# A change to a kernel

A Trainium2 kernel in raw Bass for eight cores. Each change is traced through the code before it is run; then its result is given, and at the end why.

## The inputs

From the reference program:

~~~python
D_MODEL = 1024
BATCH = 8
SEQ = 2048
DEPTH = 1
MIX_WIDTH = D_MODEL
CONV_WIDTH = MIX_WIDTH // 2
CONV_K = 3
RET_WIDTH = MIX_WIDTH - CONV_WIDTH
RET_HEADS = 4
RET_HEAD_DIM = RET_WIDTH // RET_HEADS
RET_CHUNK = 128
ROPE_BASE = 10000.0
N_IN_COLS = 3 * CONV_WIDTH + 4 * RET_WIDTH
D_FF = -(-8 * D_MODEL // (3 * 256)) * 256
DN_ALPHA = float((2 * DEPTH) ** 0.25)
DN_BETA = float((8 * DEPTH) ** -0.25)
LN_EPS = 1e-5
N_MOD = 6
def setup_inputs(seed: int = 0) -> dict:
    key = jax.random.key(seed)
    ks = jax.random.split(key, 16)
    d = D_MODEL
    f32 = jnp.float32
    x = jax.random.normal(ks[0], (BATCH, SEQ, d), f32)
    c = jax.random.normal(ks[1], (BATCH, d), f32)
    ada_w = jax.random.normal(ks[2], (DEPTH, d, N_MOD * d), f32) * d ** -0.5
    ada_b = jax.random.normal(ks[3], (DEPTH, N_MOD * d), f32) * 0.01
    w_in = jax.random.normal(ks[4], (DEPTH, d, N_IN_COLS), f32) * d ** -0.5
    v_lo = 3 * CONV_WIDTH + 2 * RET_WIDTH
    w_in = w_in.at[:, :, v_lo:v_lo + RET_WIDTH].multiply(DN_BETA)
    conv_w = jax.random.normal(ks[5], (DEPTH, CONV_K, CONV_WIDTH), f32) * CONV_K ** -0.5
    w_out = jax.random.normal(ks[6], (DEPTH, MIX_WIDTH, d), f32) * MIX_WIDTH ** -0.5 * DN_BETA
    ln1_g = 1.0 + 0.01 * jax.random.normal(ks[7], (DEPTH, d), f32)
    ln1_b = 0.01 * jax.random.normal(ks[8], (DEPTH, d), f32)
    w_gate = jax.random.normal(ks[9], (DEPTH, d, D_FF), f32) * d ** -0.5
    w_up = jax.random.normal(ks[10], (DEPTH, d, D_FF), f32) * d ** -0.5
    w_down = jax.random.normal(ks[11], (DEPTH, D_FF, d), f32) * D_FF ** -0.5 * DN_BETA
    ln2_g = 1.0 + 0.01 * jax.random.normal(ks[12], (DEPTH, d), f32)
    ln2_b = 0.01 * jax.random.normal(ks[13], (DEPTH, d), f32)
    return {"x": x, "c": c, "ada_w": ada_w, "ada_b": ada_b, "w_in": w_in,
            "conv_w": conv_w, "w_out": w_out, "ln1_g": ln1_g, "ln1_b": ln1_b,
            "w_gate": w_gate, "w_up": w_up, "w_down": w_down,
            "ln2_g": ln2_g, "ln2_b": ln2_b}
~~~

## The kernel

This version passes the check below. Parts that the changes do not touch are left out, as marked.

~~~python
import contextlib
import numpy as np
import ml_dtypes
import concourse.bass as bass
import concourse.mybir as mybir
from concourse.bass_utils import run_bass_kernel_spmd
F32 = mybir.dt.float32
BF16 = mybir.dt.bfloat16
U8 = mybir.dt.uint8
AF = mybir.ActivationFunctionType
ALU = mybir.AluOpType
D = 1024
# ... lines 13 to 23 left out
NIT = 18
class Arena:
# ... lines 26 to 29 left out
    def alloc(self, shape_free, dtype, at=None):
        n = int(np.prod(shape_free)) * {F32: 4, BF16: 2, U8: 1}[dtype]
        if at is None:
# ... lines 33 to 36 left out
        if len(shape_free) > 1:
            names = " ".join("d%d" % i for i in range(len(shape_free)))
            ap = ap.rearrange("p (%s) -> p %s" % (names, names), **{"d%d" % i: int(v) for i, v in enumerate(shape_free)})
        return ap
def fillers():
    F = {n: [[], [], [], []] for n in range(NIT)}
    def x(tb, lo, hi):
        return [("x", 8 * tb + dc) for dc in range(lo, hi)]
    def conv(i):
        return [("c1", i), ("c2", i), ("c3", i)]
    def ada(j):
        return [("ada", j)]
    def out(m):
        return [("out", m, 0), ("out", m, 1)]
    def h2(tb, lo, hi):
        return [("h2", 8 * tb + dc) for dc in range(lo, hi)]
    F[0][0] = conv(4)
    c = conv(5)
# ... lines 55 to 61 stand in the diff
    F[7][3] += x(3, 0, 2)
    F[8] = [x(3, 2, 4), x(3, 4, 6), x(3, 6, 8) + ada(7), [("c1", 12)]]
    F[9] = [[("c2", 12)], [("c1", 13)], [("c3", 12)], [("c2", 13)]]
    F[10] = [[("c1", 14)], [("c3", 13)], [("c2", 14)], [("c1", 15)]]
    F[11] = [[("c3", 14)], [], [("c2", 15)], [("c3", 15)]]
    for n in (12, 13, 14):
        a, b = out(2 * n - 24), out(2 * n - 23)
        F[n] = [[a[0]], [a[1]], [b[0]], [b[1]]]
    a, b = out(6), out(7)
    F[15] = [h2(0, 0, 2), h2(0, 2, 4), [a[0]], [a[1]] + h2(0, 4, 5) + [b[0]] + h2(0, 5, 6) + [b[1]]]
    a, b, c, d = out(8), out(9), out(10), out(11)
# ... lines 73 to 78 stand in the diff
    def gu(gi, fi, b, li=None):
        nonlocal k
        P.append(("gu", k, len(loads) - 1 if li is None else li, gi, fi, b, 0))
        k += 1
    for fi in range(3):
        loads.append((0, fi))
        gu(0, fi, 0)
    for fi in range(3):
        gu(0, fi, 1, fi)
        P.append(("aff", fi))
        P.append(("out", 12 + fi))
    extra = {3: [("out", 15), ("h2", 2, 0)], 4: [("h2", 2, 1), ("h2", 2, 2)], 5: [("h2", 2, 3), ("norm", 15)],
             6: [("h2", 3, 0), ("h2", 3, 1)], 7: [("h2", 3, 2), ("h2", 3, 3)]}
    for fi in range(3, 8):
        loads.append((0, fi))
        gu(0, fi, 0)
        gu(0, fi, 1)
        P.append(("aff", fi))
        P.extend(extra[fi])
    for fi in range(8):
        loads.append((0, fi))
        gu(0, fi, 2)
        P.append(("fold", fi))
        gu(0, fi, 3)
        P.append(("aff", 8 + fi))
    P.extend(("dn", 0, n) for n in range(16))
    for fi in range(7):
        loads.append((1, fi))
        for b in range(4):
            gu(1, fi, b)
            if b == 1:
                P.append(("fold", 8 + fi))
    P.extend(("dn", 1, n) for n in range(16))
    for fi in range(7):
        loads.append((2, fi))
        gu(2, fi, 0)
        P.append(("fold", 15 + fi))
        gu(2, fi, 1)
    for fi in range(7):
        loads.append((2, fi))
        gu(2, fi, 2)
        P.append(("dn", 2, fi))
    P.append(("dn", 2, 7))
    for part in (1, 2):
        for fi in range(7):
            P.append(("gu", k, len(loads) - 7 + fi, 2, fi, 3, part))
            k += 1
            if part == 1 and fi % 2 == 0:
                P.append(("dn", 2, 8 + fi // 2))
            if part == 2 and fi in (2, 5):
                P.append(("dn", 2, 12 + fi // 3))
    P.extend(("dn", 2, n) for n in range(14, 16))
    return P, loads
PART = {0: slice(0, 512), 1: slice(0, 256), 2: slice(256, 512)}
def build(S):
    NT = S // 128
# ... lines 135 to 143 left out
    adabg_d = din("ada_bg", [2, D])
# ... lines 145 to 162 left out
    adaw_v = adaw_d.rearrange("(kc p) n -> p kc n", p=128)
    win_v = win_d.rearrange("(kc p) n -> p kc n", p=128)
    wg_v = wg_d.rearrange("(kc p) n -> p kc n", p=128)
    wu_v = wu_d.rearrange("(kc p) n -> p kc n", p=128)
# ... lines 167 to 188 left out
    G_m = A.alloc([D], F32)
    G_f = A.alloc([D], F32)
# ... lines 191 to 236 left out
    h2T = [A.alloc([8, 512], BF16, at=X0 + 8192 * i if i < 2 else K0 + 8192 * (i - 1)) for i in range(NB)]
    xn3 = [A.alloc([D], F32, at=at) for at in (K0 + 24576, K0 + 28672, H0, H0 + 4096)]
    wgu.append(A.alloc([2, 8, 128], BF16, at=K0 + 32768))
    NW = 4
    wgu += [A.alloc([2, 8, 128], BF16, at=X0 + 4096 * i) for i in range(3)]
    adab = [A.alloc([8, 1024], BF16, at=at) for at in (Y0 + 8192, Y0 - 16384)]
    adal = [A.alloc([8, 512], BF16, at=at) for at in (G0, Y0 - 8192)]
    Cs4 = [A.alloc([512], F32, at=Y0 - 16384 + 2048 * i) for i in range(3)] + [Cs]
    yv4 = [A.alloc([512], F32, at=Y0 - 10240 + 2048 * i) for i in range(3)] + [yv]
    ub4 = [A.alloc([514], F32, at=at) for at in (Y0 - 4096, Y0 + 8192, Y0 + 8192 + 2112)] + [ubuf]
    qk_t = [A.alloc([1024], BF16, at=Y0 + 16384 + 2048 * i) for i in range(4)] + [qk_tm[n % 2] for n in range(4, NT)]
    v_t = [A.alloc([512], BF16, at=G0 + 8192 + 1024 * i) for i in range(4)] + [v_tm[n % 2] for n in range(4, NT)]
    sg_t = [A.alloc([512], F32, at=Y0 + 24576 + 2048 * i) for i in range(4)] + [sg[n % 2] for n in range(4, NT)]
# ... lines 250 to 256 stand in the diff
        "act_sc act_h act_v act_sg act_yT act_cs act_qkT act_u16 act_rn act_x1 act_h2 act_si act_x2 "
        "dve_z dve_mod dve_h dve_ada dve_m2 dve_rb dve_u dve_pm dve_yv dve_yc dve_bn dve_mv dve_u32a "
        "dve_res dve_bn1 dve_mv1 dve_nmr1 dve_lng dve_lnb dve_a dve_dn dve_bn2 dve_mv2 dve_lng2 dve_last "
        "pl_c pl_ve pl_rstd pl_nmr pl_qk pl_yret pl_u32 pl_wout pl_ve1 pl_rstd1 pl_wd pl_ve2 pl_rstd2 pl_lnb2"
    ).split()
    with contextlib.ExitStack() as st:
        s = {k: st.enter_context(nc.semaphore(k)) for k in names}
        d_ada = [s["d_ada%d" % i] for i in range(4)]
        d_win = [s["d_win%d" % i] for i in range(7)]
        d_rope = [s["d_rope%d" % i] for i in range(2)]
        d_xt = [s["d_xt%d" % i] for i in range(2)]
        d_wgu = [s["d_wgu%d" % i] for i in range(NW + 3)]
        d_wd = [s["d_wd%d" % i] for i in range(2)]
        d_out = [s["d_out%d" % i] for i in range(4)]
# ... lines 271 to 279 stand in the diff
        AUXL = list(AUX)
        load_last = [max(k for k in range(len(GU)) if GU[k][0] == i) for i in range(len(LOADS))]
        load_first = [min(k for k in range(len(GU)) if GU[k][0] == i) for i in range(len(LOADS))]
        a_done = {(gi, b, t): max(k for k in range(len(GU)) if GU[k][1] == gi and GU[k][3] == b and PART[GU[k][4]].start <= 128 * t) + 1
                  for gi in range(3) for b in range(4) for t in range(4)}
        def wslot(li):
            return li % NW if li < len(LOADS) - 3 else NW + li - (len(LOADS) - 3)
        def wcount(li):
            return 32 * (li // NW + 1 if li < len(LOADS) - 3 else 1)
        def pair(p):
            return 4 if AUX[p] % 2 == 0 else 6
        @block.tensor
        def _(e):
            def mod_columns(w, bk, col):
                for j in range(4):
                    for kc in range(8):
                        ins = e.matmul(ps[bk][:, col + j:col + j + 1], lhsT=w[:, kc, j * 128:(j + 1) * 128],
                                       rhs=sc_bf[:, kc:kc + 1], start=(kc == 0), stop=(kc == 7))
                ins.then_inc(s["pe_ada"], 1)
            def x_group(dc, bk):
                for t in range(4):
                    ins = e.transpose(ps[bk][:, t * 128:(t + 1) * 128], xblk[:, t, dc * 128:(dc + 1) * 128], identf)
                ins.then_inc(s["pe_x"], 1)
# ... lines 303 to 308 stand in the diff
            def proj_tok(n, j0, done):
                tb, t = divmod(n, 4)
                for kc in range(8):
                    for j in (j0, j0 + 1):
                        ins = e.matmul(ps[j], lhsT=hT[tb % 2][:, kc, t * 128:(t + 1) * 128], rhs=win[:, 3 + j, kc, :],
                                       start=(kc == 0), stop=(kc == 7))
                        if kc == 7:
                            ins.then_inc(done, 1)
            def proj_first(t, j, bk):
                for kc in range(8):
                    ins = e.matmul(ps[bk], lhsT=hT[0][:, kc, t * 128:(t + 1) * 128], rhs=win[:, 3 + j, kc, :],
                                   start=(kc == 0), stop=(kc == 7))
                return ins
            e.wait_ge(s["d_idf"], 16)
            e.wait_ge(s["d_x"], 64)
            for dc in range(7):
                x_group(dc, dc + 1)
            e.wait_ge(s["act_sc"], 1)
            for i, blk in enumerate(ADA_FIRST):
# ... lines 328 to 332 left out
            e.wait_ge(s["act_h"], 4)
            e.wait_ge(s["dve_h"], 4)
# ... lines 335 to 339 left out
                proj_conv(1, cc, 4 + cc).then_inc(s["pe_c2"], 1)
            e.wait_ge(d_win[2], 16)
            for cc in range(4):
                e.wait_ge(s["act_cs"], cc + 1)
                proj_conv(2, cc, cc).then_inc(s["pe_c3"], 1)
            e.wait_ge(d_win[3], 16)
            for t in range(4):
                e.wait_ge(s["dve_u"], t + 1)
                proj_first(t, 0, 4 + t).then_inc(s["pe_qk"], 1)
            e.wait_ge(s["d_x"], 128)
            for dc in range(8):
                if dc < 4:
                    e.wait_ge(s["dve_yc"], dc + 1)
# ... lines 353 to 360 stand in the diff
                    e.wait_ge(s["act_cs"], it[1] + 1)
                if it[0] == "c2":
                    e.wait_ge(s["dve_u"], it[1] + 1)
                if it[0] == "c3":
                    e.wait_ge(s["dve_yc"], it[1] + 1)
                if it[0] == "ada":
                    e.wait_ge(s["dve_ada"], it[1] + 1)
                if it[0] == "out":
                    e.wait_ge(s["dve_res"], 2 * it[1] + it[2] + 1)
                if it[0] == "h2":
                    e.wait_ge(s["act_h2"], it[1] + 1)
            def out_half(m, half, bk):
                tb, t = divmod(m, 4)
                for kc in range(8):
                    ins = e.matmul(ps[bk], lhsT=yT[:, tb, kc, t * 128:(t + 1) * 128], rhs=wout[:, kc, half * 512:(half + 1) * 512],
                                   start=(kc == 0), stop=(kc == 7))
                ins.then_inc(s["pe_out"], 1)
            def h2_group(g, bk):
                tb, dc = divmod(g, 8)
                for t in range(4):
                    ins = e.transpose(ps[bk][:, t * 128:(t + 1) * 128], R[tb * 4 + t][:, dc * 128:(dc + 1) * 128], identf)
# ... lines 382 to 388 stand in the diff
                elif it[0] == "ada":
                    j, blk = it[1], ADA_LATER[it[1]]
                    e.wait_ge(d_ada[j % 2], 16 * (j // 2 + 1))
                    if blk in VEC_COL:
                        mod_columns(adal[j % 2], bk, 0)
                    else:
                        e.wait_ge(s["act_sc"], 2)
                        for kc in range(8):
                            ins = e.matmul(ps[bk], lhsT=sc_bc[:, kc, :], rhs=adal[j % 2][:, kc, :], start=(kc == 0), stop=(kc == 7))
# ... lines 398 to 405 stand in the diff
                elif it[0] == "c3":
                    proj_conv(2, it[1], bk).then_inc(s["pe_c3"], 1)
                elif it[0] == "out":
                    e.wait_ge(s["pl_wout"], 8)
                    e.wait_ge(s["dve_yc"], 4 * (it[1] // 4 + 1))
                    e.wait_ge(s["act_yT"], it[1] + 1)
                    out_half(it[1], it[2], bk)
                elif it[0] == "h2":
                    e.wait_ge(s["act_x1"], 4 * (it[1] // 8 + 1))
                    h2_group(it[1], bk)
            def transpose_qk(n):
                e.wait_ge(s["pl_qk"], 2 * n + 2 if n >= 4 else n + 5)
                if n == 0:
                    e.wait_ge(s["d_idb"], 16)
                    e.wait_ge(s["act_v"], 1)
                if n >= 2:
                    e.wait_ge(s["act_yT"], n - 1)
# ... lines 423 to 430 left out
            def state(n):
# ... lines 432 to 434 left out
                else:
                    e.wait_ge(s["act_rn"], 4 * n)
# ... lines 437 to 440 left out
            def transpose_y(n):
                e.wait_ge(s["pl_yret"], n + 1)
                e.wait_ge(s["dve_pm"], min(n + 2, NT))
                if n == NT - 1:
                    e.wait_ge(s["act_yT"], NT - 1)
# ... lines 446 to 448 left out
            def retention(n):
# ... lines 450 to 452 left out
                else:
                    e.wait_ge(s["act_v"], NT)
                    e.wait_ge(s["act_rn"], 4 * n)
                if n > 0:
                    e.wait_ge(s["act_u16"], n)
                for h in range(4):
                    o = ps[6][:, h * 128:(h + 1) * 128]
                    ins = e.matmul(o, lhsT=Pm[:, h, :], rhs=v_t[n][:, h * 128:(h + 1) * 128], start=True, stop=(n == 0))
                    if n > 0:
                        ins = e.matmul(o, lhsT=qkT[:, h, :], rhs=U16[:, h, :], start=False, stop=True)
                ins.then_inc(s["pe_r"], 1)
            def first_gate(lo, hi):
                e.wait_ge(d_win[6], 16)
                for t in range(lo, hi):
                    e.wait_ge(s["dve_rb"], 4 + t + 1)
                    proj_first(t, 3, t).then_inc(s["pe_vg"], 1)
            for it in FILL[0][0]:
                fill(it)
            e.wait_ge(d_win[4], 16)
            for t in range(4):
                proj_first(t, 1, t).then_inc(s["pe_qk"], 1)
            e.wait_ge(d_win[5], 16)
            for t in range(4):
                if t == 2:
                    e.wait_ge(s["dve_u"], 5)
                if t == 3:
                    e.wait_ge(s["dve_yc"], 5)
                proj_first(t, 2, (5, 6, 7, 4)[t]).then_inc(s["pe_vg"], 1)
            for n in range(1, NT):
                before_S, before_qk, before_vg, after = FILL[n]
                transpose_qk(n - 1)
                if n == 1:
                    first_gate(0, 2)
                for it in before_S:
                    fill(it)
                scores(n - 1)
                state(n - 1)
                if n == 1:
                    first_gate(2, 4)
# ... lines 492 to 498 stand in the diff
                    proj_tok(n, 0, s["pe_qk"])
                if n >= 2:
                    transpose_y(n - 2)
                retention(n - 1)
                if n == 1:
                    e.wait_ge(s["act_v"], 4)
                for it in before_vg:
# ... lines 506 to 511 stand in the diff
            def gate_up(k):
                li, gi, fi, b, part = GU[k]
                w, pb, cs = wslot(li), 2 * (k % 2), PART[part]
                ncol = cs.stop - cs.start
                e.wait_ge(d_wgu[w], wcount(li))
                if gi == 0:
                    e.wait_ge(s["act_h2"], 8 * (b + 1))
                if k == 1:
                    e.wait_ge(s["act_sg"], NT)
                if k >= 2:
                    e.wait_ge(s["dve_a"], k - 1)
                for gu in range(2):
                    for kc in range(8):
                        ins = e.matmul(ps[pb + gu][:, 0:ncol], lhsT=wgu[w][:, gu, kc, :], rhs=h2T[b][:, kc, cs],
                                       start=(kc == 0), stop=(kc == 7))
# ... lines 527 to 537 stand in the diff
                if p[0] == "h2":
                    e.wait_ge(s["act_h2"], 8 * p[1] + 2 * p[2] + 2)
                if p[0] == "dn":
                    e.wait_ge(s["dve_dn"], 2 * NT * p[1] + 2 * p[2] + 2)
            def down(gi, n, pb):
                tb, t = divmod(n, 4)
                ng = FF_GROUPS[gi][1] - FF_GROUPS[gi][0]
                e.wait_ge(s["dve_a"], a_done[gi, tb, t])
                e.wait_ge(s["pl_wd"], FF_GROUPS[gi][1])
                for half in range(2):
                    for fi in range(ng):
                        ins = e.matmul(ps[pb + half], lhsT=aT[:, tb, fi, t * 128:(t + 1) * 128],
                                       rhs=wd_s[:, fi, half * 512:(half + 1) * 512], start=(fi == 0), stop=(fi == ng - 1))
# ... lines 551 to 573 left out
            for p in P[3:]:
                if p in AUX:
                    pair_free(AUX[p])
                if p[0] == "gu":
                    gate_up(p[1])
                elif p[0] == "out":
                    e.wait_ge(s["act_yT"], p[1] + 1)
                    out_half(p[1], 0, pair(p))
                    out_half(p[1], 1, pair(p) + 1)
                elif p[0] == "h2":
# ... lines 584 to 586 left out
                elif p[0] == "dn":
                    down(p[1], p[2], pair(p))
        @block.scalar
        def _(e):
            e.wait_ge(s["d_c"], 16)
            e.activation(out=sc_bf, in_=c_s, func=AF.Silu).then_inc(s["act_sc"], 1)
            e.activation(out=sc_bc, in_=c_s.unsqueeze(2).to_broadcast([128, 8, 128]), func=AF.Silu).then_inc(s["act_sc"], 1)
            def h_evac(g, bk):
                tb, dc = divmod(g, 8)
                e.wait_ge(s["pe_x"], g + 1)
                e.activation(out=hT[tb % 2][:, dc, :], in_=ps[bk], func=AF.Identity,
                             bias=modT[:, dc:dc + 1], scale=modT[:, 8 + dc:9 + dc]).then_inc(s["act_h"], 1)
            e.wait_ge(s["dve_mod"], 2)
            for dc in range(4):
                h_evac(dc, dc + 1)
            for cc in range(4):
                e.wait_ge(s["pe_c1"], cc + 1)
                e.activation(out=Cs4[cc], in_=ps[cc], func=AF.Copy).then_inc(s["act_cs"], 1)
# ... lines 605 to 609 left out
            e.wait_ge(s["d_mask"], 48)
            for dc in range(4):
                h_evac(8 + dc, dc)
            def x1_norm(m):
                B = l1[m % 2]
                e.wait_ge(s["dve_nmr1"], m + 1)
                e.activation(out=R[m], in_=R[m], func=AF.Identity, bias=B["nmr"][:, 0:1],
                             scale=B["rstd"][:, 0:1]).then_inc(s["act_x1"], 1)
            def h2_evac(g, bk):
                tb, dc = divmod(g, 8)
                e.wait_ge(s["pe_h2"], g + 1)
                e.activation(out=h2T[tb][:, dc, :], in_=ps[bk], func=AF.Identity,
                             bias=mod2[:, 8 + dc:9 + dc], scale=mod2[:, dc:dc + 1]).then_inc(s["act_h2"], 1)
            def fill(it):
                if it[0] == "x":
                    h_evac(it[1], ring(it))
                elif it[0] == "c1":
                    e.wait_ge(s["pe_c1"], it[1] + 1)
                    e.wait_ge(s["dve_u"], it[1])
                    e.activation(out=Cs, in_=ps[ring(it)], func=AF.Copy).then_inc(s["act_cs"], 1)
                elif it[0] == "h2":
# ... lines 631 to 636 left out
            def norm_heads(n):
                e.wait_ge(s["pl_nmr"], n + 1)
                e.wait_ge(s["pl_yret"], n)
                for h in range(4):
                    e.activation(out=rn[:, h, :], in_=ps[6][:, h * 128:(h + 1) * 128], func=AF.Identity,
                                 bias=nmr[:, h:h + 1], scale=rstd[:, h:h + 1]).then_inc(s["act_rn"], 1)
            def y_evac(n):
                tb, t = divmod(n, 4)
                e.wait_ge(s["pe_try"], n + 1)
                e.activation(out=yT[:, tb, 4:8, t * 128:(t + 1) * 128],
                             in_=psb[5][:, 0:512].rearrange("p (h i) -> p h i", h=4), func=AF.Copy).then_inc(s["act_yT"], 1)
            for it in FILL[0][0]:
                fill(it)
            for t in range(4):
                e.wait_ge(s["pe_vg"], t + 1)
                v_evac(t, (5, 6, 7, 4)[t])
# ... lines 653 to 659 stand in the diff
                        e.wait_ge(s["pe_vg"], 4 + t + 1)
# ... lines 661 to 666 stand in the diff
                e.wait_ge(s["pe_r"], n)
                e.activation(out=U16, in_=U32, func=AF.Copy).then_inc(s["act_u16"], 1)
                if n >= 13:
                    x1_norm(2 * n - 25)
                for it in before_vg:
                    fill(it)
                norm_heads(n - 1)
                if n >= 4:
                    e.wait_ge(s["pe_vg"], 2 * n + 1)
                    v_evac(n, 2)
                    e.wait_ge(s["pe_vg"], 2 * n + 2)
                    if n >= 6:
                        e.wait_ge(s["pl_yret"], n - 1)
                    e.activation(out=sg_t[n], in_=ps[3], func=AF.Silu).then_inc(s["act_sg"], 1)
# ... lines 681 to 691 left out
            x1_norm(6)
            fill(FILL[16][1][2])
            y_evac(NT - 2)
            x1_norm(7)
# ... lines 696 to 699 left out
            x1_norm(8)
# ... lines 701 to 703 left out
            x1_norm(9)
# ... lines 705 to 708 left out
            x1_norm(10)
# ... lines 710 to 715 left out
            for p in P[3:]:
                if p[0] == "gu":
                    silu(p[1])
                elif p[0] == "out":
                    x1_norm(p[1] - 1)
                elif p[0] == "norm":
                    x1_norm(p[1])
                elif p[0] == "h2":
                    h2_evac(8 * p[1] + 2 * p[2], pair(p))
                    h2_evac(8 * p[1] + 2 * p[2] + 1, pair(p) + 1)
                elif p[0] == "dn" and p[1] == 2 and 1 <= p[2] < NT - 1:
                    x2_norm(p[2] - 1)
        @block.vector
        def _(e):
# ... lines 730 to 738 left out
            e.wait_ge(s["d_abT"], 16)
# ... lines 740 to 747 left out
            for dc in range(4, 8):
                e.wait_ge(s["pe_x"], dc + 1)
                e.tensor_scalar(out=hT[0][:, dc, :], in0=ps[(dc + 1) % 8], scalar1=modT[:, 8 + dc:9 + dc],
                                scalar2=modT[:, dc:dc + 1], op0=ALU.mult, op1=ALU.add).then_inc(s["dve_h"], 1)
            def conv_u(i, bk, C, u):
                e.wait_ge(s["act_cs"], i + 1)
                e.wait_ge(s["pe_c2"], i + 1)
                e.tensor_tensor(out=u[:, 2:514], in0=ps[bk], in1=C, op=ALU.mult).then_inc(s["dve_u"], 1)
            def conv_taps(i, u, y):
                cc = i % 4
                e.wait_ge(s["dve_u"], i + 1)
# ... lines 759 to 771 left out
            e.wait_ge(s["d_mask"], 48)
# ... lines 773 to 778 left out
            def rotate(r, n, bk):
# ... lines 780 to 788 left out
                e.tensor_tensor(out=rB[r % 2], in0=src[:, :, ::-1, :], in1=stab, op=ALU.mult).then_inc(s["dve_rb"], 1)
            for t in range(4):
                rotate(t, t, 4 + t)
            for dc in range(4, 8):
                e.wait_ge(s["pe_x"], 8 + dc + 1)
                e.tensor_scalar(out=hT[1][:, dc, :], in0=ps[dc], scalar1=modT[:, 8 + dc:9 + dc],
                                scalar2=modT[:, dc:dc + 1], op0=ALU.mult, op1=ALU.add).then_inc(s["dve_h"], 1)
            def stats(src, B, bn, mvs, n):
                for half in range(2):
                    ins = e.bn_stats(out=B["bn6"][:, half, :], in_=src[:, half * 512:(half + 1) * 512])
                ins.then_inc(bn, 1)
                e.wait_ge(bn, n + 1)
                e.bn_aggr(out=B["mv"], in_=B["bn6"].rearrange("p a b -> p (a b)")).then_inc(mvs, 1)
            def shift_row(n, B, rstds, done):
                e.wait_ge(rstds, n + 1)
                e.scalar_tensor_tensor(out=B["nmr"], in0=B["mv"][:, 0:1], scalar=-1.0, in1=B["rstd"], op0=ALU.mult,
# ... lines 805 to 816 left out
                shift_row(m, l1[m % 2], s["pl_rstd1"], s["dve_nmr1"])
            def gated(places):
                for it in places:
                    if it[0] == "c2":
                        i = it[1]
                        e.wait_ge(s["dve_yv"], 3 * i)
                        e.tensor_tensor(out=ubuf[:, 0:2], in0=halo[:, i % 4, :], in1=zero2, op=ALU.add)
                        conv_u(i, ring(it), Cs, ubuf)
            def fill(it):
                if it[0] == "ada":
                    j, blk = it[1], ADA_LATER[it[1]]
                    e.wait_ge(s["pe_ada"], 4 + j + 1)
                    if blk in VEC_COL:
# ... lines 830 to 837 stand in the diff
                        e.wait_ge(s["dve_ada"], 6)
                        e.wait_ge(s["d_lnT"], 32)
                        e.tensor_tensor(out=mod2[:, 0:8], in0=lnT[:, 0:8], in1=modT[:, 24:32], op=ALU.mult)
                        e.tensor_tensor(out=mod2[:, 8:16], in0=lnT[:, 8:16], in1=modT[:, 24:32], op=ALU.mult).then_inc(s["dve_m2"], 1)
                        e.wait_ge(s["dve_m2"], 1)
                        e.tensor_tensor(out=mod2[:, 8:16], in0=mod2[:, 8:16], in1=modT[:, 16:24], op=ALU.add).then_inc(s["dve_m2"], 1)
                elif it[0] == "c2":
                    i = it[1]
                    e.wait_ge(s["dve_yc"], i)
                    conv_taps(i, ubuf, yv)
                elif it[0] == "c3":
                    conv_out(it[1], ring(it), yv)
                elif it[0] == "out":
# ... lines 851 to 867 left out
            for it in FILL[0][0]:
                gated([it])
# ... lines 870 to 872 left out
            for n in range(1, NT):
                before_S, before_qk, before_vg, after = FILL[n]
                for it in before_S:
                    if it[0] != "c2":
                        fill(it)
                mask(n - 1)
                e.wait_ge(s["pe_T"], n)
                if n > 1:
                    e.wait_ge(s["act_u16"], n - 1)
                e.tensor_tensor(out=U32, in0=ps[6].rearrange("p (h i) -> p h i", h=4), in1=U32, op=ALU.add).then_inc(s["dve_u32a"], 1)
                if n >= 13:
                    shift_row1(2 * n - 25)
                for it in [i for i in before_S if i[0] == "c2"] + before_qk:
                    gated([it])
                    fill(it)
# ... lines 888 to 898 stand in the diff
                    if it[0] != "ada":
                        fill(it)
                for it in after:
                    gated([it])
                    fill(it)
            def glu(k):
                li, gi, fi, b, part = GU[k]
                cs = PART[part]
                ncol = cs.stop - cs.start
                e.wait_ge(s["pe_gu"], 2 * k + 2)
                e.wait_ge(s["act_si"], k + 1)
                e.tensor_tensor(out=aT[:, b, fi, cs], in0=ps[2 * (k % 2) + 1][:, 0:ncol], in1=sgate[k % 4][:, 0:ncol],
                                op=ALU.mult).then_inc(s["dve_a"], 1)
# ... lines 912 to 935 left out
            def affine_x1(n):
                if n == 0:
                    e.wait_ge(s["d_ln"], 32)
# ... lines 939 to 953 left out
            def center_x2(n):
                e.wait_ge(s["dve_mv2"], n + 1)
                if n == 0:
                    e.wait_ge(s["d_ln"], 64)
                    e.wait_ge(s["pl_wd"], NFC)
                if n >= 4:
                    e.wait_ge(d_out[n % 4], 16 * (n // 4))
                e.scalar_tensor_tensor(out=xn3[n % 4], in0=R[n], scalar=l2[n % 2]["mv"][:, 0:1], in1=lng, op0=ALU.subtract,
                                       op1=ALU.mult).then_inc(s["dve_lng2"], 1)
            def center_half(n, half):
                hs = slice(half * 512, (half + 1) * 512)
                e.wait_ge(s["dve_mv2"], n + 1)
                e.wait_ge(d_out[n % 4], 16 * (n // 4))
                e.scalar_tensor_tensor(out=xn3[n % 4][:, hs], in0=R[n][:, hs], scalar=l2[n % 2]["mv"][:, 0:1], in1=lng[:, hs],
                                       op0=ALU.subtract, op1=ALU.mult).then_inc(s["dve_lng2"], 1)
            def finish_half(n, half):
                hs = slice(half * 512, (half + 1) * 512)
                xh = xn3[n % 4][:, hs]
                e.wait_ge(s["pl_rstd2"], n + 1)
# ... lines 973 to 979 stand in the diff
                    residual(p[1], 0, pair(p))
                    residual(p[1], 1, pair(p) + 1)
                    row_stats1(p[1])
                    shift_row1(p[1] - 1)
                elif p[0] == "norm":
                    shift_row(p[1], l1[p[1] % 2], s["pl_rstd1"], s["dve_nmr1"])
                elif p[0] == "aff":
                    affine_x1(p[1])
                elif p[0] == "dn":
                    n = p[2]
                    down_add(p[1], n, pair(p))
                    if p[1] == 2:
                        e.wait_ge(s["dve_dn"], 2 * NT * 2 + 2 * n + 2)
# ... lines 993 to 1000 stand in the diff
                for half in range(2):
                    finish_half(n, half)
        @block.gpsimd
        def _(e):
            def ada_load(w, sem, blk):
                e.dma_start(out=w, in_=adaw_v[:, :, blk * 512:(blk + 1) * 512]).then_inc(sem, 16)
            for i, blk in enumerate(ADA_FIRST):
                e.dma_start(out=adab[i], in_=adaw_v[:, :, blk * 1024:(blk + 1) * 1024]).then_inc(d_ada[2 + i], 16)
            for j in range(7):
                e.dma_start(out=win[:, j, :, :], in_=win_v[:, :, j * 512:(j + 1) * 512]).then_inc(d_win[j], 16)
            e.memset(mone, -1.0)
            e.memset(eps1, LN_EPS)
# ... lines 1013 to 1017 left out
            def qk_add(r, n, c0):
                e.wait_ge(s["dve_rb"], r + 1)
# ... lines 1020 to 1025 left out
            def rstd_row(n, B, mvs, ves, rstds, normed):
# ... lines 1027 to 1029 left out
                e.tensor_tensor(out=B["ve"], in0=B["mv"][:, 1:2], in1=eps1, op=ALU.add).then_inc(ves, 1)
                e.wait_ge(ves, n + 1)
                e.tensor_tensor(out=B["rstd"], in0=B["ve"], in1=mhalf[:, 0:1], op=ALU.pow).then_inc(rstds, 1)
            def wgu_load(i):
                gi, fi = LOADS[i]
                fc = FF_GROUPS[gi][0] + fi
                if i == NW - 1:
                    e.wait_ge(s["act_yT"], NT)
# ... lines 1038 to 1044 left out
            def head_rstd(n):
# ... lines 1046 to 1049 left out
                e.wait_ge(s["act_rn"], 4 * n)
# ... lines 1051 to 1053 left out
            def gate_mul(n):
                e.wait_ge(s["act_rn"], 4 * n + 4)
# ... lines 1056 to 1059 left out
            def fold_out(kc):
                e.wait_ge(s["d_wst"], 16 * (kc + 1))
                e.wait_ge(s["dve_ada"], 2)
                e.tensor_tensor(out=wout[:, kc, :], in0=wstage, in1=G_m, op=ALU.mult).then_inc(s["pl_wout"], 1)
# ... lines 1064 to 1093 left out
            def fold_down(fc):
# ... lines 1095 to 1101 left out
                e.tensor_tensor(out=wd_s[:, fc - FF_GROUPS[gi][0], :], in0=wst3[fc % 2], in1=G_f, op=ALU.mult).then_inc(s["pl_wd"], 1)
# ... lines 1103 to 1109 left out
            for p in P[3:]:
                if p[0] == "gu":
# ... lines 1112 to 1117 left out
                elif p[0] == "dn" and p[1] == 2:
# ... lines 1119 to 1123 left out
        def _(e):
            def x_load(tb):
                for t in range(4):
                    n = tb * 4 + t
                    e.dma_start(out=xblk[:, t, :], in_=x_d[n * 128:(n + 1) * 128, :]).then_inc(s["d_x"], 16)
            def xt_load(m):
                if m >= 2:
                    e.wait_ge(s["dve_res"], 2 * (m - 1))
                e.dma_start(out=xt[m % 2], in_=x_d[m * 128:(m + 1) * 128, :]).then_inc(d_xt[m % 2], 16)
            e.dma_start(out=c_s, in_=c_d).then_inc(s["d_c"], 16)
            e.dma_start(out=identf, in_=identf_d).then_inc(s["d_idf"], 16)
            x_load(0)
            e.dma_start(out=abT, in_=adabT_d).then_inc(s["d_abT"], 16)
            e.dma_start(out=maskT, in_=maskT_d).then_inc(s["d_mask"], 16)
            e.dma_start(out=dec, in_=dec_d).then_inc(s["d_mask"], 16)
            e.dma_start(out=convw.rearrange("p a b -> p (a b)"), in_=convw_d).then_inc(s["d_mask"], 16)
            e.dma_start(out=identb, in_=identb_d).then_inc(s["d_idb"], 16)
            e.dma_start(out=rope[0].rearrange("p a b -> p (a b)"), in_=rope_d[0]).then_inc(d_rope[0], 16)
            e.wait_ge(s["pe_x"], 8)
# ... lines 1143 to 1156 stand in the diff
                if n == 4:
                    e.wait_ge(s["pe_x"], 24)
                    x_load(3)
                if 3 <= n < 11:
                    kc = n - 3
                    e.wait_ge(s["pl_wout"], kc)
                    e.dma_start(out=wstage, in_=wout_d[kc * 128:(kc + 1) * 128, :]).then_inc(s["d_wst"], 16)
                if n == 8:
                    e.wait_ge(s["dve_rb"], 16)
                    e.dma_start(out=rope[1].rearrange("p a b -> p (a b)"), in_=rope_d[3]).then_inc(d_rope[1], 16)
                if n == 11:
                    e.wait_ge(s["pe_vg"], 24)
                    xt_load(0)
                    xt_load(1)
                if n == 13:
                    e.wait_ge(s["pl_wout"], 8)
                    e.wait_ge(s["dve_yc"], NT)
                    e.dma_start(out=lng, in_=ln1g_d.partition_broadcast(128)[:, 0, :]).then_inc(s["d_ln"], 16)
                    e.dma_start(out=lnb, in_=ln1b_d.partition_broadcast(128)[:, 0, :]).then_inc(s["d_ln"], 16)
# ... lines 1176 to 1181 left out
            for fc in range(NFC):
# ... lines 1183 to 1185 left out
                if fc == 10:
                    e.wait_ge(s["dve_lnb"], NT)
                    e.dma_start(out=lng, in_=ln2g_d.partition_broadcast(128)[:, 0, :]).then_inc(s["d_ln"], 16)
                    e.dma_start(out=lnb, in_=ln2b_d.partition_broadcast(128)[:, 0, :]).then_inc(s["d_ln"], 16)
# ... lines 1190 to 1201 left out
    NT = S // 128
# ... lines 1203 to 1222 left out
def make_in_maps(S, x, c, ada_w, ada_b, w_in, conv_w, w_out, ln1_g, ln1_b, w_gate, w_up, w_down, ln2_g, ln2_b):
    B = x.shape[0]
# ... lines 1225 to 1236 left out
    for b in range(B):
# ... lines 1238 to 1242 left out
def kernel(x, c, ada_w, ada_b, w_in, conv_w, w_out, ln1_g, ln1_b, w_gate, w_up, w_down, ln2_g, ln2_b):
    x = np.asarray(x)
    B, S, _ = x.shape
    in_maps = make_in_maps(S, x, c, ada_w, ada_b, w_in, conv_w, w_out, ln1_g, ln1_b, w_gate, w_up, w_down, ln2_g, ln2_b)
    if S not in _NC_CACHE:
        _NC_CACHE[S] = build(S)
    nc = _NC_CACHE[S]
    res = run_bass_kernel_spmd(nc, in_maps, core_ids=list(range(B)))
    return np.stack([np.asarray(r["out"], dtype=np.float32) for r in res.results], axis=0)
~~~

## The check

Each version is built for the chip and then run in the instruction-level simulator with its race detector on. The run must end, and the outputs must be finite and agree with the reference within bounds. A version can fail by a data race, a semaphore race, a deadlock, NaN or inf, wrong values, a read of memory that it has not written, or a refusal by the build. The simulator fills memory that was never written with NaN and refuses most reads of bytes that still belong to an earlier tile. The race detector takes semaphore waits and drains, with what follows from them, as order. Queue order serves between TensorE's matmuls and transposes, except in the row-tile case below; on another engine it does not order a compute instruction's write after an earlier compute instruction's read, whatever the distance. It also counts as data races, when nothing orders them, two engines on one PSUM bank and 32-partition quadrant, reads included; two matmuls from different row tiles of one tiling mode into one bank and quadrant; and two Pool instructions in which different Q7 cores both read or both write the same 16 partitions, the cores being counted from each operand's start partition. A wait on an engine's compute instruction covers its earlier compute instructions. Most reads of SBUF or PSUM bytes last written under another tensor's name are refused, padding included.

## Change 1, to the kernel above

~~~diff
--- before.py
+++ after.py
@@ -55,7 +55,7 @@
     F[1] = [[], [], [c[0]], [c[1]] + ada(0) + [c[2]]]
     for n in (2, 3):
         c = conv(4 + n)
-        F[n] = [[c[0]], x(2, 4 * n - 8, 4 * n - 6), [c[1]] + x(2, 4 * n - 6, 4 * n - 4), ada(n - 1) + [c[2]]]
+        F[n] = [[c[0]] + x(2, 4 * n - 8, 4 * n - 7), x(2, 4 * n - 7, 4 * n - 5), [c[1]] + x(2, 4 * n - 5, 4 * n - 4), ada(n - 1) + [c[2]]]
     for n in (4, 5, 6, 7):
         c = conv(4 + n)
         F[n] = [[c[0]], [], [c[1]] + ada(n - 1), [c[2]]]
@@ -73,6 +73,17 @@
     F[16] = [[a[0]], h2(0, 6, 7) + [a[1]] + h2(0, 7, 8), [b[0]], [b[1]] + h2(1, 0, 1)]
     F[17] = [h2(1, 1, 2) + [c[0]] + h2(1, 2, 3), [c[1]] + h2(1, 3, 5), h2(1, 5, 6) + [d[0]] + h2(1, 6, 8) + [d[1]], []]
     return F
+def filler_banks(items):
+    B = {("x", 16 + dc): dc % 4 for dc in range(8)}
+    B.update({("x", 24 + dc): dc for dc in range(4)})
+    B.update({("h2", g): (2, 3, 2, 3, 0, 1, 2, 3)[g] for g in range(8)})
+    B.update({("h2", 8 + g): (6, 6, 6, 6, 5, 6, 5, 6)[g] for g in range(8)})
+    k = 0
+    for it in items:
+        if it not in B:
+            B[it] = (4, 7)[k % 2]
+            k += 1
+    return B
 def ffn_order():
     P, loads = [], []
     k = 0
@@ -250,7 +261,7 @@
     ps = [nc.alloc_psum_tensor("ps%d" % i, [128, 512], F32).ap() for i in range(8)]
     psb = [p.bitcast(BF16) for p in ps]
     names = (
-        "d_c d_abT d_idf d_idb d_lnT d_gates d_mask d_x d_rope0 d_rope1 d_wst d_ln "
+        "d_c d_abT d_idf d_idb d_lnT d_gate0 d_gate1 d_mask d_x d_rope0 d_rope1 d_wst d_ln "
         "d_xt0 d_xt1 d_wgu0 d_wgu1 d_wgu2 d_wgu3 d_wgu4 d_wgu5 d_wgu6 d_out0 d_out1 d_out2 d_out3 d_wd0 d_wd1 "
         "d_ada0 d_ada1 d_ada2 d_ada3 d_win0 d_win1 d_win2 d_win3 d_win4 d_win5 d_win6 "
         "pe_ada pe_x pe_qk pe_vg pe_c1 pe_c2 pe_c3 pe_trqk pe_S pe_r pe_T pe_try pe_out pe_h2 pe_gu pe_dn "
@@ -271,9 +282,14 @@
         block = st.enter_context(nc.Block())
         FILL = fillers()
         ITEMS = [it for n in range(NIT) for place in FILL[n] for it in place]
-        POS = {it: i for i, it in enumerate(ITEMS)}
+        BANK = filler_banks(ITEMS)
+        LAST = {}
+        PREV = {}
+        for it in ITEMS:
+            PREV[it] = LAST.get(BANK[it], ("none",))
+            LAST[BANK[it]] = it
         def ring(it):
-            return (4, 7)[POS[it] % 2]
+            return BANK[it]
         P, LOADS = ffn_order()
         GU = [p[2:] for p in P if p[0] == "gu"]
         AUX = {p: i for i, p in enumerate(q for q in P if q[0] in ("out", "h2", "dn"))}
@@ -303,6 +319,8 @@
             def proj_conv(j, i, bk):
                 tb, cc = divmod(i, 4)
                 for kc in range(8):
+                    if j == 0 and i == 4 and kc == 4:
+                        e.wait_ge(s["dve_h"], 8)
                     ins = e.matmul(ps[bk], lhsT=win[:, j, kc, cc * 128:(cc + 1) * 128], rhs=hT[tb % 2][:, kc, :],
                                    start=(kc == 0), stop=(kc == 7))
                 return ins
@@ -353,8 +371,7 @@
                 else:
                     e.wait_ge(s["dve_rb"], dc - 3)
                 x_group(dc, dc)
-            def ring_free(i):
-                it = ITEMS[i - 2] if i >= 2 else ("none",)
+            def left(it):
                 if it[0] == "x":
                     e.wait_ge(s["act_h"], it[1] - 7)
                 if it[0] == "c1":
@@ -382,7 +399,23 @@
                 ins.then_inc(s["pe_h2"], 1)
             def fill(it):
                 bk = ring(it)
-                ring_free(POS[it])
+                left(PREV[it])
+                if it in (("x", 16), ("x", 17), ("x", 18), ("x", 19)):
+                    e.wait_ge(s["act_sg"], it[1] - 15)
+                if it in (("x", 24), ("x", 25)):
+                    e.wait_ge(s["dve_rb"], 16)
+                if it in (("x", 26), ("x", 27)):
+                    e.wait_ge(s["act_sg"], 8)
+                if it in (("h2", 0), ("h2", 1)):
+                    e.wait_ge(s["act_sg"], NT - 1)
+                if it in (("h2", 4), ("h2", 5)):
+                    e.wait_ge(s["dve_rb"], 2 * NT)
+                if it in (("h2", 6), ("h2", 7)):
+                    e.wait_ge(s["act_sg"], NT)
+                if it == ("h2", 8):
+                    e.wait_ge(s["act_rn"], 4 * NT)
+                if it == ("h2", 12):
+                    e.wait_ge(s["act_yT"], NT)
                 if it[0] == "x":
                     e.wait_ge(s["d_x"], 64 * (it[1] // 8 + 1))
                     x_group(it[1] % 8, bk)
@@ -398,8 +431,6 @@
                         ins.then_inc(s["pe_ada"], 1)
                 elif it[0] == "c1":
                     e.wait_ge(s["act_h"], 8 * (it[1] // 4))
-                    if it[1] == 4:
-                        e.wait_ge(s["dve_h"], 8)
                     proj_conv(0, it[1], bk).then_inc(s["pe_c1"], 1)
                 elif it[0] == "c2":
                     proj_conv(1, it[1], bk).then_inc(s["pe_c2"], 1)
@@ -492,7 +523,7 @@
                 for it in before_qk:
                     fill(it)
                 if n >= 4:
-                    e.wait_ge(s["act_h"], 8 * (n // 4))
+                    e.wait_ge(s["act_h"], {4: 16, 8: 18}.get(n, 8 * (n // 4)))
                     e.wait_ge(s["dve_rb"], 2 * n)
                     if n == 4:
                         e.wait_ge(s["act_sg"], 4)
@@ -506,6 +537,10 @@
                     fill(it)
                 if n >= 4:
                     e.wait_ge(s["act_sg"], n)
+                    if n == 8:
+                        e.wait_ge(s["act_h"], 20)
+                    if n == NT - 1:
+                        e.wait_ge(s["act_h2"], 4)
                     proj_tok(n, 2, s["pe_vg"])
                 for it in after:
                     fill(it)
@@ -527,11 +562,11 @@
                     ins.then_inc(s["pe_gu"], 1)
             def pair_free(a):
                 if a == 0:
-                    ring_free(len(ITEMS))
-                    ring_free(len(ITEMS) + 1)
-                    e.wait_ge(s["act_yT"], NT)
+                    left(LAST[4])
+                    left(LAST[5])
                 if a == 1:
-                    e.wait_ge(s["act_rn"], 4 * NT)
+                    left(LAST[6])
+                    left(LAST[7])
                 p = AUXL[a - 2] if a >= 2 else ("none",)
                 if p[0] == "out":
                     e.wait_ge(s["dve_res"], 2 * p[1] + 2)
@@ -653,7 +688,7 @@
             for n in range(1, NT):
                 before_S, before_qk, before_vg, after = FILL[n]
                 qk_evac(n - 1)
-                if n >= 13:
+                if 13 <= n < 15:
                     x1_norm(2 * n - 26)
                 if n == 1:
                     for t in range(4):
@@ -661,6 +696,8 @@
                         e.activation(out=sg_t[t], in_=ps[t], func=AF.Silu).then_inc(s["act_sg"], 1)
                 for it in before_S + before_qk:
                     fill(it)
+                if n == 15:
+                    x1_norm(4)
                 if n >= 2:
                     y_evac(n - 2)
                 e.wait_ge(s["pl_u32"], n)
@@ -830,8 +867,8 @@
                         mod_add(blk, ps[ring(it)][:, 0:4], s["dve_ada"])
                     else:
                         G, half = (G_m, blk - 4) if blk < 6 else (G_f, blk - 10)
-                        if j == 0:
-                            e.wait_ge(s["d_gates"], 32)
+                        if j in (0, 6):
+                            e.wait_ge(s["d_gate%d" % (j // 6)], 16)
                         hs = slice(half * 512, (half + 1) * 512)
                         e.tensor_tensor(out=G[:, hs], in0=ps[ring(it)], in1=G[:, hs], op=ALU.add).then_inc(s["dve_ada"], 1)
                     if j == 5:
@@ -888,11 +925,12 @@
                 head_stats(n - 1)
                 if n >= 4:
                     rotate(2 * n, n, 0)
+                gated(before_vg)
+                if n >= 4:
                     rotate(2 * n + 1, n, 1)
                 for it in before_vg:
                     if it[0] == "ada":
                         fill(it)
-                gated(before_vg)
                 if 12 <= n < 15:
                     shift_row1(2 * n - 24)
                 for it in before_vg:
@@ -973,7 +1011,8 @@
                 e.wait_ge(s["dve_lng2"], n + 1 if n < NT - 1 else NT + half)
                 e.scalar_tensor_tensor(out=xh, in0=xh, scalar=l2[n % 2]["rstd"][:, 0:1], in1=lnb[:, hs],
                                        op0=ALU.mult, op1=ALU.add).then_inc(s["dve_last"], 1)
-            for p in P[3:]:
+            centre = None
+            for i, p in enumerate(P[3:]):
                 if p[0] == "gu":
                     glu(p[1])
                 elif p[0] == "out":
@@ -993,8 +1032,10 @@
                         if n >= 2:
                             e.wait_ge(s["pl_ve2"], n - 1)
                         stats(R[n], l2[n % 2], s["dve_bn2"], s["dve_mv2"], n)
-                        if n < NT - 1:
-                            center_x2(n)
+                        centre = n
+                if centre is not None and centre < NT - 1 and (p[0] == "gu" or P[i + 4][0] == "dn"):
+                    center_x2(centre)
+                    centre = None
             center_half(NT - 1, 0)
             center_half(NT - 1, 1)
             for n in (NT - 2, NT - 1):
@@ -1143,14 +1184,14 @@
             e.wait_ge(d_win[2], 16)
             x_load(1)
             e.wait_ge(d_win[5], 16)
+            e.dma_start(out=G_m, in_=adabg_d[0:1, :].partition_broadcast(128)[:, 0, :]).then_inc(s["d_gate0"], 16)
             e.dma_start(out=rope[1].rearrange("p a b -> p (a b)"), in_=rope_d[1]).then_inc(d_rope[1], 16)
-            e.dma_start(out=G_m, in_=adabg_d[0:1, :].partition_broadcast(128)[:, 0, :]).then_inc(s["d_gates"], 16)
-            e.dma_start(out=G_f, in_=adabg_d[1:2, :].partition_broadcast(128)[:, 0, :]).then_inc(s["d_gates"], 16)
             e.dma_start(out=lnT[:, 0:8], in_=ln1gT_d).then_inc(s["d_lnT"], 16)
             e.dma_start(out=lnT[:, 8:16], in_=ln1bT_d).then_inc(s["d_lnT"], 16)
             e.wait_ge(s["pe_x"], 16)
             e.wait_ge(d_win[6], 16)
             x_load(2)
+            e.dma_start(out=G_f, in_=adabg_d[1:2, :].partition_broadcast(128)[:, 0, :]).then_inc(s["d_gate1"], 16)
             e.wait_ge(s["dve_rb"], 8)
             e.dma_start(out=rope[0].rearrange("p a b -> p (a b)"), in_=rope_d[2]).then_inc(d_rope[0], 16)
             for n in range(3, NT):
~~~

### Trace

1. Hunks in order.
 - fillers: the x(2,...) transposes in F[2] and F[3] are split 1/2/1 over the places instead of 0/2/2.
 - filler_banks: a fixed PSUM bank per filler. x 16..23 go to banks 0-3 twice, x 24..27 to 0-3, h2 0..15 to listed banks, and the rest alternate 4, 7.
 - names: d_gates becomes d_gate0 and d_gate1.
 - PREV/LAST: the previous filler in the same bank.
 - proj_conv: a wait on dve_h 8 before kc 4 of c1 4.
 - ring_free becomes left(it), with extra waits in fill for x and h2.
 - c1 filler: the dve_h 8 wait is removed.
 - proj_tok: act_h thresholds 16, 18, 20 and act_h2 4.
 - pair_free: left(LAST[4..7]).
 - ACT: x1_norm(4) is moved later in n = 15.
 - DVE: gate waits, gated(before_vg) before the second rotate, center_x2 deferred.
 - sync: G_m and G_f loads are reordered.

2. The x split. For n = 2 the places get x 16, then x 17 and 18, then x 19; for n = 3 they get 20, then 21 and 22, then 23. Banks are 0, 1, 2, 3 each time. PE waits `act_sg >= it-15`, so 1..4 for x 16..19. ACT's Silu reads `ps[t]` for t = 0..3 in n = 1, so each bank has been left by then. x 20 follows x 16 in bank 0: `left` waits act_h 16-7 = 9. ACT's count is 4 + 4 for blocks 0 and 1, and x 16 makes 9. This matches.

3. Handing banks 0-3 to proj_tok. At n = 4, act_h 16 covers x 23. x 24 and 25 wait dve_rb 16; rotate r = 14 and 15 at n = 7 give 16. x 26 and 27 wait act_sg 8, which is Silu of n = 7, and v_evac from bank 2 is earlier on ACT. At n = 8, act_h 18 frees banks 0 and 1, and 20 frees 2 and 3: 16 + 2 and 16 + 4. The counts agree, and ACT runs those evacuations before anything that needs proj_tok(8).

4. The moved dve_h wait. The old c1 filler waited `act_h >= 8`, then `dve_h >= 8` for i = 4, before any matmul. Now the wait sits in proj_conv under `if j == 0 and i == 4 and kc == 4`. For hT[1], chunks kc 0..3 are written by ACT (act_h 5..8) and kc 4..7 by DVE (dve_h 5..8). As an input guard the move is exact: matmuls 0..3 read only ACT's chunks. The question is whether the old wait also guarded the output bank.

5. Output bank of c1 4. ITEMS begins with F[0][0] = c1 4, c2 4, c3 4. None is in B's fixed entries, so k = 0 gives c1 4 bank 4, c2 4 bank 7 and c3 4 bank 4. PREV of c1 4 is `("none",)`, so `left` waits for nothing. None of the listed x/h2 conditions in fill names it.

6. Who last used bank 4. PE runs `for dc in range(8)` with `x_group(dc, dc)`; for dc = 4 it waits dve_rb 1 and transposes block 1 into ps[4], bringing pe_x to 13. DVE, after its four rotates, runs `e.wait_ge(s["pe_x"], 8 + dc + 1)` and then a tensor_scalar with `in0=ps[dc]` into `hT[1][:, dc, :]`. For dc = 4 it reads all 512 columns of bank 4 and makes dve_h 5.
 After x_group(4,4), PE runs x_group 5, 6, 7 with waits dve_rb 2, 3, 4. All four rotates precede the dc = 4 evacuation on DVE, so dve_rb 4 says nothing about it. Then come only function definitions and `for it in FILL[0][0]: fill(it)`.

7. Does act_h 8 close it? ACT's `h_evac(8 + dc, dc)` for dc 0..3 waits pe_x 9..12 and reads banks 0..3. No printed line makes it wait on dve_h. Lines 605 to 609 on ACT are left out, and they stand before those evacuations. The printed waits give act_h 8 no link to the DVE read of bank 4, which needs pe_x 13. So PE's first matmul, kc = 0 with start=True, writes all of ps[4] on 128 partitions while the DVE read of the transposed x may be pending or running. The wait at kc 4 comes four matmuls too late.

8. Nature of this. It is a write after read on one PSUM bank across TensorE and VectorE with no semaphore between. The Trainium skill's PSUM page says that TensorE and VectorE on one bank and quadrant at once collide, and that the hardware does not arbitrate. The detector counts unordered pairs, so no unlucky timing is needed. If the matmul landed first, hT[1] chunk 4 would hold garbage, but that is a consequence. c2 4 in bank 7 comes after the kc 4 wait in PE order, so dc = 7 is safe.

9. Remaining places. G_m is awaited at j = 0 by d_gate0 16 and G_f at j = 6 by d_gate1 16, one DMA per semaphore, which is unambiguous. G_f has its own allocation, and its load comes well ahead of its first add.

10. DVE order for n >= 4: gated(before_vg) needs pe_c2. PE reaches that c2 after proj_tok(n,0), transpose_y and retention. Their printed waits are on earlier work (mask n-1, pl_yret of n-2), not on rotate(2n+1). No cycle shows.

11. h2 banks. h2 0 and 1 (banks 2, 3) wait act_sg 15. proj_tok(15, 2) waits act_h2 4, which covers h2 2 and 3 as well. h2 4 and 5 (banks 0, 1) wait dve_rb 32, after the rotates of n = 15. h2 8 in bank 6 waits act_rn 64, and h2 12 in bank 5 waits act_yT 16. Each matches its bank's last reader.

12. center_x2 deferral. For centre = n, stats of n+1 write l2[(n+1)%2], the other buffer. `P[i + 4]` is the item after p, as p = P[i + 3]. At the last item centre = 15 fails `centre < NT - 1` first, so no index runs past the end. This closes.

13. Weighing. The bank hand-overs of x and h2 and the gate semaphores are consistent. The moved dve_h wait kept its input role but lost its second role, freeing bank 4 from the DVE evacuation of block 1, chunk 4. That pair is unordered on every schedule and is met early, before the retention loop. The forecast is a data race on PSUM bank 4, between the DVE read `in0=ps[dc]` at dc = 4 and the first matmul of c1 4.

Verdict before the run: it fails with a data race (chance of passing: 5 in 100).

### Result

The version failed with a data race.

~~~text
PsumBankConflict: PSUM bank conflict (core 0): PE WRITE(ps4) and the earlier DVE READ(ps4) both use PSUM bank 4, partitions 0-31, and nothing orders them: the earlier instruction is DVE instruction #45 and engine PE is only synchronized with DVE instructions through #44.
Prior Instruction I-6212 : DVE TensorScalarPtr out=[dt.bfloat16@arena_set+78592:[[105984, 128], [1, 512]]] in=[dt.float32@ps4_set:[[512, 128], [1, 512]], dt.float32@arena_set+1036:[[52992, 128], [1, 1]], dt.float32@arena_set+1028:[[52992, 128], [1, 1]]] op0=AluOpType.mult reverse0=False op1=AluOpType.add reverse1=False apply_transpose=False is_tensor_scalar_addr=False is_scalar_tensor_tensor=False is_tensor_tensor_scan=False negate_second_output=False  update:S[dve_h]++1
Current Instruction I-396 :  PE Matmult out=[dt.float32@ps4_set:[[512, 128], [1, 512]]] in=[dt.bfloat16@arena_set+76544:[[105984, 128], [1, 512]], dt.bfloat16@arena_set+35584:[[105984, 128], [1, 128]]] start_tensor_calc=True stop_tensor_calc=False tile_size=(128, 128) tile_position=(0, 0) 
~~~

## Trying a fix

Steps 5 to 7 found it. DVE instruction #45, I-6212, is the dc = 4 evacuation that makes dve_h 5; PE, synchronized only through #44, starts c1 4 with I-396 on ps4. The bank needs `dve_h` 5 before kc 0, while the input wait for 8 can stay at kc 4.

~~~diff
--- before.py
+++ after.py
@@ -432,4 +432,6 @@
                 elif it[0] == "c1":
                     e.wait_ge(s["act_h"], 8 * (it[1] // 4))
+                    if it[1] == 4:
+                        e.wait_ge(s["dve_h"], 5)
                     proj_conv(0, it[1], bk).then_inc(s["pe_c1"], 1)
                 elif it[0] == "c2":
~~~

The count dve_h 5 comes from the read of bank 4 itself, so c1 4 now starts after it. That read needs only pe_x 13, which PE has already given, so no cycle arises. The wait for 8 still precedes c2 4 in bank 7 and the later uses of banks 5 and 6. The main risk is a second fault in the new h2 banks or the deferred centring, hidden by this early stop; the printed counts there agree. Chance of passing: 87 in 100.

The patched version passed the check.

The run confirms that `dve_h` 5 before kc 0 orders the bank, and that no second fault stood behind the first in the simulator; the patched version was not run on a chip. The patch cures the fault. It gives up the start of c1 4 ahead of the chunk 4 evacuation, but keeps the overlap of kc 0 to 3 with the evacuations of chunks 5 to 7. The printed code shows no other place to mend.

## Why change 1 failed

The rule that decides the case is that one PSUM bank and quadrant may be accessed by only one engine at a time, and a wait, direct or through other engines, must order one engine's access before the next engine's. It stands in the check's own rules and on the Trainium skill's PSUM page, which reports wrong data and status 1004 on overlap, so a chip is exposed too. Before the change, `dve_h` 8 ahead of the first matmul of c1 4 protected both bank 4 and the inputs.

The trace in hindsight. The forecast was right, and by the true cause. Steps 5 to 7 decided it: bank 4 with no predecessor, DVE's dc = 4 read as its last reader, and `act_h` 8 giving no order to that read. The recount of pe_x 13, dve_h 5, act_h 9, 18 and 20, dve_rb 16 and 32 and act_rn 64 agrees.

Step 7 noted that ACT's lines 605 to 609 were left out; the message settles that doubt, since PE had no order with the read. Step 9 rests on the left-out ADA_LATER for which j first adds into G_f. Steps 3 and 9 to 12 concern code that the patched version keeps, and its pass agrees with them in the simulator.

To carry over. When a wait is moved later inside a matmul group because its inputs are needed only there, check whether it also ordered the group's output PSUM bank after an earlier read or write by another engine, since the first matmul already writes that bank.
